# A change to a kernel

A Trainium2 kernel in raw Bass. Each change is traced through the code before it is run; then its result is given, and at the end why.

## The inputs

From the reference program:

~~~python
D_MODEL = 1024
BATCH = 1
SEQ = 512
DEPTH = 1
MIX_WIDTH = D_MODEL
ATTN_WIDTH = MIX_WIDTH // 2
SSM_WIDTH = MIX_WIDTH - ATTN_WIDTH
HEAD_DIM = 64
N_HEADS = ATTN_WIDTH // HEAD_DIM
DILATED_BRANCHES = ((128, 1), (512, 4), (2048, 16))
BLOCK = 128
SSM_GROUP = 16
N_SSM_GROUPS = SSM_WIDTH // SSM_GROUP
STATE_DIM = 64
D_FF = 2816
IN_WIDTH = 3 * ATTN_WIDTH + SSM_WIDTH
NORM_EPS = 1e-6
DT_MIN = 1e-3
DT_MAX = 1e-1
DEPTH_2 = 2
D_MIX = D_MODEL
D_POOL = D_MIX // 2
D_HGRN = D_MIX - D_POOL
POOL_WINDOWS = (2, 4, 8, 16)
N_POOL_GROUPS = len(POOL_WINDOWS)
POOL_GROUP_DIM = D_POOL // N_POOL_GROUPS
HGRN_HEADS = 4
HGRN_HEAD_DIM = D_HGRN // HGRN_HEADS
CHUNK = 64
D_IN = D_POOL + 4 * D_HGRN
D_FF_2 = ((8 * D_MODEL // 3 + 127) // 128) * 128
ALPHA = (2.0 * DEPTH_2) ** 0.25
BETA = (8.0 * DEPTH_2) ** -0.25
LN_EPS = 1e-5
RMS_EPS = 1e-6
_drawn_inputs = setup_inputs
def setup_inputs(seed=0):
    out = dict(first_inputs(seed))
    for name, value in second_inputs(seed + 1).items():
        if name != "x":
            out[name + "_2"] = value
    return out
def setup_inputs(seed=0):
    import zlib
    import numpy as np
    out = dict(_drawn_inputs(seed))
    spreads = {}
    factors = {'a_re': 64.0,
     'b_glu': 8.0,
     'ffn2_post_g': 3.235,
     'pool_scale_2': 8.0,
     'hgrn_norm_g_2': 24.543,
     'b_re': 2.845,
     'b_im': 2.882,
     'c_re': 2.846,
     'c_im': 2.725}
    for name, (base, spread) in spreads.items():
        noise = np.random.default_rng([zlib.crc32(name.encode()), seed]).standard_normal(out[name].shape)
        drawn = base * np.exp(spread * noise) if base else spread * noise
        out[name] = __import__('jax').numpy.asarray(drawn.astype(out[name].dtype))
    for name, factor in factors.items():
        out[name] = (out[name] * factor).astype(out[name].dtype)
    return out
~~~

## The kernel

This version passes the check below. Parts that the changes do not touch are left out, as marked.

~~~python
import math
import concourse.bass as bass
from concourse import mybir
P = 128
T = 512
D = 1024
KD = D // P
NF = 2816 // P
F32 = mybir.dt.float32
F32R = mybir.dt.float32r
U8 = mybir.dt.uint8
ALU = mybir.AluOpType
ACT = mybir.ActivationFunctionType
AX_X = mybir.AxisListType.X
MUL, ADD, SUB = ALU.mult, ALU.add, ALU.subtract
# ... lines 16 to 36 left out
PAIRED = ("a0", "b0", "a1", "b1")
N_PAIRS = (NF // 2 - 1) * 4
HALF = T // 2
KEPT = 4
# ... lines 41 to 45 left out
START = {}
# ... lines 47 to 53 left out
    START[_name] = _at
# ... lines 55 to 57 left out
def stream_plan():
    plan = []
    def groups(name, cols):
        for k in range(KD):
            plan.extend((n, k, c) for n, c in zip(name, cols))
    def halves(name, between=lambda: None):
        plan.extend((name, k, c) for c in range(4) for k in range(4))
        between()
        plan.extend((name, 4 + k, c) for c in range(4) for k in range(4))
# ... lines 67 to 72 stand in the diff
    ffn_in("f1_in", "f1_in", NF)
    rows("f1_out", NF, KD)
    for cols in ((12, 13, 14, 15), (8, 9, 10, 11), (0, 1, 4, 5), (2, 3, 6, 7)):
        groups(("mix_in",) * 4, cols)
    halves("mix_out", lambda: rows("glu", 4, 4))
    ffn_in("f2_in", "f2_in", NF)
# ... lines 79 to 92 stand in the diff
    plan = []
    for l in range(2):
        for n in (1, 2):
            for j in range(2, NF, 2):
                for k in range(4):
                    for kk, jj in ((k, j + 1), (k + 4, j + 1), (k, j), (k + 4, j)):
                        plan.extend((f"{m}{n}_{l}", kk, jj) for m in ("gate", "up"))
    return plan
class Tally:
    def then_inc(self, *a):
        return self
# ... lines 104 to 119 left out
    def done(self, name, *keys, empties=()):
        n = self.count[name] = self.count.get(name, 0) + 1
        if self.counting:
            for key in keys:
                assert key not in self.value, key
                self.value[key] = (name, n)
            for use in empties:
                self.emptied.setdefault(use, []).append((name, n))
        return self.sem(name), 1
    def at(self, key):
        if self.counting:
            return None, 0
        name, n = self.value[key]
        return self.sem(name), n
# ... lines 134 to 139 left out
class Banks:
# ... lines 141 to 143 left out
        self.before = {}
# ... lines 145 to 156 left out
    def let_go(self, use):
        self.held.discard(self.of[use])
def build(nc, x_d, w_d, pair_d, cst_d, s5_d, att_d, msk_d, out_d):
    n_units = w_d.shape[0]
    S = Steps(nc)
    B = Banks()
    top = [1152]
    def at(name, shape, dt, offset=None):
        size = math.prod(shape[1:]) * (1 if dt == U8 else 4)
        if offset is None:
            offset = top[0]
            top[0] += (size + 31) // 32 * 32
        return nc.alloc_sbuf_tensor_at(name, list(shape), dt, offset=offset)
# ... lines 170 to 199 left out
    cb = at("cb", [P, 4, T], F32)
# ... lines 201 to 222 left out
    Al, o_al = ar("Al", [P, NF, T], F32R)
    Af, _ = ar("Af", [P, NF, T], F32, o_al)
    Ah, o_ah = ar("Ah", [P, NF, T], F32R)
    Y, _ = ar("Y", [P, KD, T], F32)
    o_t = o_ah + KEPT * T * 4
    TF, _ = ar("TF", [P, 2, 4, 4, HALF], F32R, o_t)
# ... lines 229 to 231 left out
    praw = [ar(f"praw{i}", [P, 16, P], F32, o)[0] for i, o in enumerate(raw_at)]
# ... lines 233 to 238 left out
    PT, _ = ar("PT", [P, 4, T], F32)
# ... lines 240 to 245 left out
    XS, _ = ar("XS", [P, 64, 2, 16], F32)
# ... lines 247 to 256 left out
    FT, _ = ar("FT", [P, 4, T], F32)
    TT, _ = ar("TT", [P, 4 * T], F32)
# ... lines 259 to 263 left out
    PA, _ = ar("PA", [P, 2, 16 + T], F32)
# ... lines 265 to 268 left out
    def bank(use):
        return bank_t[B.of.get(use, 0)]
# ... lines 271 to 274 left out
    def f32(ap):
        return ap.bitcast(F32)
    landed = [S.sem(f"weights{i}") for i in range(NS)]
    pair_in = [S.sem(f"pairs{i}") for i in range(4)]
# ... lines 279 to 290 left out
    def pair_slots(v):
        li, s = divmod(v, N_PAIRS)
        q = START[PAIRED[li]] // 16 % 2
        return (2, q, 3, 1 - q)[s % 4], (2, q, 1 - q)[s % 3]
    def row_done(st, k):
        return ("x", "f2", k) if st == "a0" else ("X", BEFORE[st], k)
    def pair_landings(v):
        return sum(pair_slots(i)[0] == pair_slots(v)[0] for i in range(v + 1))
    def tensor_program(pe):
        pos = [0]
        def tile(n=1):
            u, t = divmod(pos[0], 8)
            while u in BLANK:
                pos[0] += 8
                u, t = divmod(pos[0], 8)
            if pos[0] == 0:
                pe.wait_ge(*S.at("first lo"))
            if pos[0] == 4 or u and t == 0:
                pe.wait_ge(*S.at(("lo", u)))
            pos[0] += n
            ends = (("unit", u),) if t + n == 8 else ()
            h = u % NS
            return whi[:, h, t * P:(t + n) * P], wlo[:, h, t * P:(t + n) * P], ends
        def open_bank(use, hold=False):
            B.take(use, hold) if S.counting else None
            for sem, n in S.empty(B.before[use]):
                pe.wait_ge(sem, n)
            return bank(use)
# ... lines 319 to 321 left out
        def mm3(b, sh, sl, mh, ml, start, stop, keys):
            pe.matmul(b, sh, mh, start=start, stop=False)
            pe.matmul(b, sl, mh, start=False, stop=False)
            signal(pe.matmul(b, sh, ml, start=False, stop=stop), keys)
        def gemm_group(use, fresh, keys=(), mid=None, idle=0, moving=(Hh, Hl), keep=False):
            mh, ml = moving
            B.take((use, 0), True), B.take((use, 1), True), B.take((use, 2), True), B.take((use, 3), True)
            bs = [bank((use, i)) for i in range(4)]
            tiles = [None] * 4
            keep_on(open_bank((use, 0)), idle)
            for i in range(4):
                hi, lo, ends = tiles[i] = tile()
# ... lines 334 to 341 left out
            for i in range(4):
                hi, lo, ends = tiles[i]
# ... lines 344 to 346 left out
            for k in range(1, KD):
                last = k == KD - 1
                if fresh and k < FIRST:
                    pe.wait_ge(*S.at(("Hh", fresh, k)))
                    for i in range(4):
                        hi, lo, ends = tiles[i] = tile()
# ... lines 353 to 355 left out
                    for i in range(4):
                        hi, lo, ends = tiles[i]
                        signal(pe.matmul(bs[i][:, :], hi, ml[:, k, :], start=False, stop=False), ends)
                else:
# ... lines 360 to 362 left out
                    for i in range(4):
                        hi, lo, ends = tile()
# ... lines 365 to 371 left out
        def gemm_tokens(use, toks, fresh, mid, idle=0, moving=(Hh, Hl)):
            mh, ml = moving
            B.take((use, 0), True), B.take((use, 1), True), B.take((use, 2), True), B.take((use, 3), True)
            bs = [bank((use, i)) for i in range(4)]
            keep_on(open_bank((use, 0)), idle)
            for k in range(KD):
                hi, lo, ends = tile(4)
# ... lines 379 to 394 left out
        def row(use, nk, mh, ml, hk, lk, fresh, keys=(), mid=None):
            b = open_bank(use, True)
            for k in range(nk):
                hi, lo, ends = tile()
# ... lines 399 to 406 left out
        def half_rows(st, hk, lk, mid=None):
            mh, ml = hi_lo.get(st, (Hh, Hl))
            for nb in range(4):
                b = open_bank((st, "row", nb), True)
                for k in range(4):
                    hi, lo, ends = tile()
# ... lines 413 to 418 left out
        def rest_rows(st, hk, lk, mid=None):
            mh, ml = hi_lo.get(st, (Hh, Hl))
            for nb in range(4):
                b = bank((st, "row", nb))
                for k in range(4, 8):
                    hi, lo, ends = tile()
# ... lines 425 to 441 left out
        def col_sums(src, b, first, keys, perm=False):
# ... lines 443 to 463 left out
        def rms_mid(st, perm=False):
# ... lines 465 to 470 left out
        def pair_group(st, j):
            v0 = PAIRED.index(st) * N_PAIRS + (j - 2) * 2
            use = (st, j)
            half = [slice(0, HALF), slice(HALF, T)]
            for k in range(4):
                v = v0 + k
                raw, hi = pair_slots(v)
# ... lines 478 to 499 left out
            for i in range(7):
                B.let_go((use, i))
        def ffn(st, rms, idle):
            if st in PAIRED:
# ... lines 504 to 510 left out
        def bank_squares(st, k):
            if 0 < k < KD - 1 and S.counting:
                B.take((st, "square", k))
        def out_rms(st, rows):
            for nb in rows:
                bank_squares(st, nb)
            post_norm(st)
        def post_norm(st):
# ... lines 519 to 526 stand in the diff
        def out_ln(st, nk, rows):
            for nb in rows(ln_mid(st, nk)):
                late = nk == KD
                if nb == 3 + late:
                    for k in range(4 + late):
# ... lines 532 to 535 left out
            if last:
                for k in range(LAST, KD):
                    B.take((st, "centred", k), True)
            def centred(k, part):
                b = bank((st, "centred", k))
                if part == 0:
                    for sem, n in S.empty(B.before[(st, "centred", k)]):
# ... lines 543 to 583 left out
        def mixer_1():
# ... lines 585 to 678 left out
            def gelu(pair):
                bs = [open_bank(("gelu", 2 * pair + e)) for e in range(2)]
# ... lines 681 to 708 left out
        def mixer_2(st):
# ... lines 710 to 800 left out
            for g in range(4):
                b = open_bank((st, "pool", g))
                hi, lo, ends = tile(5 if g == 3 else 1)
# ... lines 804 to 841 left out
    def scalar_program(act):
        next_hi = [0]
        def hi_to(tile, end=n_units - 1):
            while next_hi[0] <= min(tile // 8 + AHEAD, end):
                hi(next_hi[0])
        def hi(u):
# ... lines 848 to 851 left out
            act.activation(whi[:, u % NS, :], wraw[:, u % NS, :], ACT.Copy).then_inc(*S.done("weights_hi", ("hi", u)))
        def pair_hi(v):
            raw, hi_slot = pair_slots(v)
            s = v % N_PAIRS
            u0 = START[PAIRED[v // N_PAIRS]] // 8
            act.wait_ge(pair_in[raw], 16 * pair_landings(v))
            if s == 0:
                act.wait_ge(*S.at(row_done(PAIRED[v // N_PAIRS], KD - 1)))
            elif s < 3:
                act.wait_ge(*S.at(("unit", u0 + 2 * s - 1)))
            else:
# ... lines 863 to 868 stand in the diff
        def table(func):
            act.activation(epsc[:, 3:4], epsc[:, 0:1], func)
        def split_hi(st, k, src, scale=1.0):
            act.activation(hi_lo.get(st, (Hh, Hl))[0][:, k, :], src, ACT.Copy, scale=scale).then_inc(
                *S.done("moving_hi", ("Hh", st, k)))
# ... lines 874 to 894 left out
        def rms_mid(st, k, n=4):
# ... lines 896 to 899 left out
            if k == KD - 1:
# ... lines 901 to 905 left out
                act.activation(Rb[:, :], bank((st, "rms"))[:, :], ACT.Copy).then_inc(
                    *S.done("scales", ("Rb", st), empties=[(st, "rms")]))
        def scale_x(st):
            for k in range(KD):
                act.wait_ge(*S.at(("Hl", st, k)))
                act.activation(X[:, k, :], X[:, k, :], ACT.Copy, scale=ALPHA).then_inc(
                    *S.done("scales", ("X scaled", st, k)))
        def ffn(st, rms, arena_free, side=None, tmp_free=()):
            for j in range(0, NF, 2):
# ... lines 915 to 925 left out
                for i in range(2):
# ... lines 927 to 930 left out
                    else:
                        if j:
                            act.wait_ge(*S.at(("product", st, j - 2 + i)))
# ... lines 934 to 940 left out
                for i in range(2):
                    act.wait_ge(*S.at(("product", st, j + i)))
                    act.activation(Ah[:, j + i, :], tmp[2 + i][:, :], ACT.Copy).then_inc(
# ... lines 944 to 946 left out
        def ffn_pairs(st, arena_free, tmp_free):
            p = START[st]
            u0 = p // 8
            v0 = PAIRED.index(st) * N_PAIRS
            for k in range(KD):
                hi_to(p + 4 * k + 3, u0 + 3)
            for k in range(4):
                act.wait_ge(*S.at(("T sums", st, k)))
                act.activation(TF[:, 0, :, k, :], Tf[:, :, k, :], ACT.Copy).then_inc(*S.done("moving_hi", ("TF hi", st, k)))
# ... lines 956 to 962 left out
            pair_hi(v0 + 2)
            for key in arena_free:
                act.wait_ge(*S.at(key))
            for i in range(2):
                act.wait_ge(*S.at(("product", st, i)))
                act.activation(Ah[:, i, :], tmp[2 + i], ACT.Copy).then_inc(*S.done("moving_hi", ("Ah", st, i)))
            for j in range(2, NF, 2):
                for k in range(4):
                    s = 2 * (j - 2) + k
                    if 0 < s < N_PAIRS - 2:
                        pair_hi(v0 + s + 2)
                    elif s >= N_PAIRS - 2:
                        hi(u0 + 4 + s - N_PAIRS + 2)
                    if k == 0 and j > 2:
                        silu_pair(st, j - 2)
                    if j == 2:
                        scale_rows(st, 2 * k)
                        scale_rows(st, 2 * k + 1)
# ... lines 981 to 991 stand in the diff
            act.activation(X[:, k, :], X[:, k, :], ACT.Copy, scale=ALPHA).then_inc(
                *S.done("scales", ("X scaled", st, k)))
        def silu_pair(st, j):
            act.wait_ge(*S.at(("blocks", st, j)))
            act.activation(cb[:, :, 0:HALF], cb[:, :, 0:HALF], ACT.Silu).then_inc(*S.done("silu", ("silu", st, j)))
        def split_a(st, j):
            act.wait_ge(*S.at(("product", st, j)))
            act.activation(Ah[:, j, :], Af[:, j, :], ACT.Copy).then_inc(*S.done("moving_hi", ("Ah", st, j)))
        def late_a(st):
# ... lines 1001 to 1008 stand in the diff
            for sem, n in S.empty(B.before.get((st, "square", k))):
                act.wait_ge(sem, n)
            act.activation(bank((st, "square", k))[:, :], src, ACT.Square).then_inc(
                *S.done("squares", ("square", st, k)))
        def out_rms(st, nk, ends, y_free, before):
            for nb in range(KD):
                if st == "f1" and nb == TURN:
                    for q in range(1, 8, 2):
                        hi_to(ends[nb - 1] + 2 * q + 4)
                        turn_w(q)
                hi_to(ends[nb] - 1)
                row = bank((st, "row", nb))[:, :]
                act.wait_ge(*S.at(("full", (st, "row", nb))))
                if nb == KD - 1:
                    table(ACT.Sqrt)
                    act.wait_ge(*S.at(("full", (before, "cols"))))
                    act.activation(sq[:, :], row, ACT.Square).then_inc(*S.done("squares", ("sq", (st, "post"))))
# ... lines 1026 to 1028 left out
                act.activation(Y[:, nb, :], row, ACT.Copy).then_inc(
                    *S.done("rows_out", ("Y", st, nb), empties=[(st, "row", nb)]))
# ... lines 1031 to 1052 left out
        def out_ln(st, nk, ends, then, li, acc_free, used):
            late = nk == KD
            for nb in range(KD):
                if nb == 3 + late:
# ... lines 1057 to 1061 left out
                    act.activation(MUb[:, :], bank((st, "mu"))[:, :], ACT.Copy).then_inc(
# ... lines 1063 to 1085 left out
            for k in range(KD):
# ... lines 1087 to 1095 left out
                if k == 0 and not then:
                    act.wait_ge(*S.at(("full", (st, "second scale"))))
                    act.activation(Rb[:, :], bank((st, "second scale"))[:, :], ACT.Copy).then_inc(
# ... lines 1099 to 1129 left out
        def mixer_1():
# ... lines 1131 to 1252 left out
            ends = [p + 32 + 4 * (nb + 1) if nb < 4 else p + 48 + KD * (nb - 3) for nb in range(KD)]
            out_rms("m1o", KD, ends, [("Hl", "m1o", 7), ("full", ("glu", 3))], "m1")
            post_norm("m1o", "f2", "g_f2pre", "recurrence")
        def mixer_2(l, st, arena_free, before):
# ... lines 1257 to 1261 left out
            for h in range(4):
                b = bank(((st, "f"), h))
                act.activation(FT[:, h, :], b[:, :], ACT.Sigmoid).then_inc(*S.done("silu", ("FT raw", st, h)))
# ... lines 1265 to 1270 left out
            for h in range(4):
                act.activation(QP[:, h, :], bank(((st, "q"), h))[:, :], ACT.Copy, scale=P ** -0.5).then_inc(
# ... lines 1273 to 1276 left out
            for m in range(4):
                act.activation(V2[:, m, :], bank(((st, "v"), m))[:, :], ACT.Copy).then_inc(
# ... lines 1279 to 1283 left out
            for g in range(4):
                act.activation(U3[:, g, 16:16 + T], bank(((st, "u"), g))[:, :], ACT.Copy).then_inc(
                    *S.done("rows_out", ("U3", st, g), empties=[((st, "u"), g)]))
            def far(n):
                for h in range(4):
# ... lines 1289 to 1296 left out
                    ins.then_inc(*S.done("rows_out", ("far", st, n, h), empties=[use]))
            def outputs(h):
                use = (st, "outputs", h)
                act.wait_ge(*S.at(("full", use)))
                act.activation(Oh[:, h, :], bank(use)[:, :], ACT.Copy).then_inc(*S.done("rows_out", ("Oh raw", st, h)))
# ... lines 1302 to 1309 left out
            def pooled_split(g):
# ... lines 1311 to 1313 left out
                act.activation(Ph[:, g, :], tmp[g][:, :], ACT.Copy).then_inc(*S.done("moving_hi", ("Ph", st, g)))
# ... lines 1315 to 1334 left out
                    head_cols(2)
                elif k == 7:
                    head_cols(3)
            p = START[st + " out"]
            so = st + "o"
# ... lines 1340 to 1346 stand in the diff
                    *S.done("silu", ("Sg", st, h), empties=[((st, "g"), h)]))
            for h in range(4):
# ... lines 1349 to 1360 stand in the diff
        act.activation(whi[:, 0, 0:512], wraw[:, 0, 0:512], ACT.Copy).then_inc(*S.done("weights_hi", "first hi"))
        for k in range(KD):
            act.wait_ge(x_in[k], 16)
            pre_norm("f1", "g_f1pre", k, None)
            if k == 0:
                act.wait_ge(*S.at("eps"))
                act.wait_ge(landed[0], 16)
                act.activation(whi[:, 0, 512:1024], wraw[:, 0, 512:1024], ACT.Copy).then_inc(
# ... lines 1369 to 1382 left out
        for l in range(2):
            a, h, b = f"a{l}", f"h{l}", f"b{l}"
            ffn_pairs(a, (("post a", "f2"), ("full", ("f2", "row", 7))) if l == 0 else
                      (("X", "b0", 7), ("full", ("b0", "row", 7))), ("last product", "b0" if l else "f2"))
# ... lines 1387 to 1389 left out
            mixer_2(l, h, ("full", (a, "row", 7)), a)
# ... lines 1391 to 1393 left out
    def vector_program(dve):
        next_lo = [0]
        slot_of = {}
        def lo_to(tile, end=n_units - 1):
            while next_lo[0] <= min(tile // 8 + AHEAD, end):
                lo(next_lo[0])
        def lo(u):
            next_lo[0] = u + 1
            if u in pool_lo or u in BLANK:
                return
# ... lines 1404 to 1415 stand in the diff
        def ffn_pairs(st, arena_free):
            p = START[st]
            u0 = p // 8
# ... lines 1419 to 1430 stand in the diff
                dve.tensor_tensor(tmp[2 + i], bank(((st, 0), 2 + i))[:, :], tmp[i], MUL).then_inc(
                    *S.done("gates", ("product", st, i), empties=[((st, 0), 2 + i)]))
            for key in arena_free:
                dve.wait_ge(*S.at(key))
            for i in range(2):
                dve.wait_ge(*S.at(("Ah", st, i)))
# ... lines 1437 to 1442 stand in the diff
                    if 0 < s < N_PAIRS - 2:
# ... lines 1444 to 1456 stand in the diff
            c11, c12, c21, c22, u2 = cb[:, 0, :], cb[:, 1, :], cb[:, 2, :], cb[:, 3, :], tmp[4][:, :]
            dve.wait_ge(*S.at(("first product", st, j)))
            dve.wait_ge(*S.at(("full", ((st, j), 3))))
            dve.tensor_tensor(u2, b(3), c11, ADD).then_inc(*S.done("blocks", ("u2", st, j), empties=[((st, j), 3)]))
            dve.wait_ge(*S.at(("u2", st, j)))
            dve.tensor_tensor(c11, b(1), c11, ADD).then_inc(*S.done("blocks", ("c11", st, j), empties=[((st, j), 1)]))
            dve.wait_ge(*S.at(("full", ((st, j), 4))))
            dve.tensor_tensor(c21, b(4), u2, SUB).then_inc(*S.done("blocks", ("w", st, j)))
            dve.wait_ge(*S.at(("w", st, j)))
            dve.tensor_tensor(c21, b(2), c21, ADD).then_inc(*S.done("blocks", ("c21", st, j), empties=[((st, j), 2)]))
            dve.wait_ge(*S.at(("full", ((st, j), 5))))
            dve.tensor_tensor(c12, b(5), u2, ADD).then_inc(*S.done("blocks", ("u4", st, j), empties=[((st, j), 5)]))
            dve.wait_ge(*S.at(("u4", st, j)))
            dve.tensor_tensor(c22, b(4), c12, SUB).then_inc(*S.done("blocks", ("c22", st, j), empties=[((st, j), 4)]))
            dve.wait_ge(*S.at(("full", ((st, j), 6))))
            dve.wait_ge(*S.at(("c22", st, j)))
            dve.tensor_tensor(c12, b(6), c12, ADD).then_inc(*S.done("blocks", ("blocks", st, j), empties=[((st, j), 6)]))
        def product(st, j):
            dve.wait_ge(*S.at(("silu", st, j)))
            last = ((("last product", st, 0), ("last product", st, 1)) if j == NF - 2 else ())
            dve.tensor_tensor(Af[:, j:j + 2, :].rearrange("p j (h t) -> p (j h) t", h=2), cb[:, :, HALF:T], cb[:, :, 0:HALF],
                              MUL).then_inc(*S.done("gates", ("product", st, j), ("product", st, j + 1), *last))
        def split_a(st, j):
            dve.wait_ge(*S.at(("Ah", st, j)))
# ... lines 1481 to 1492 stand in the diff
            if scale is None:
                ins = dve.tensor_tensor(ml[:, k, :], src, f32(mh[:, k, :]), SUB)
            else:
                ins = dve.scalar_tensor_tensor(ml[:, k, :], src, scale, f32(mh[:, k, :]), MUL, SUB)
            ins.then_inc(*S.done("moving_lo", ("Hl", st, k), empties=empties))
# ... lines 1498 to 1508 left out
        def ffn(st, rms, arena_free, side=None):
            for j in range(0, NF, 2):
                p = START[st] + j // 2 * 4 * KD
                for k in range(KD):
                    lo_to(p + 4 * k + 3)
# ... lines 1514 to 1520 left out
                if rms:
                    if j == 0:
                        dve.wait_ge(*S.at(("Rb", st)))
                    for i in range(2):
                        if j:
                            dve.wait_ge(*S.at(("product", st, j - 2 + i)))
                        dve.tensor_tensor(tmp[i][:, :], gate[i], Rb[:, :], MUL).then_inc(
                            *S.done("gates", ("gate in", st, j + i), empties=[((st, j), i)]))
                for i in range(2):
                    dve.wait_ge(*S.at(("gate" if rms else "silu", st, j + i)))
                    if j:
                        dve.wait_ge(*S.at(("Al", st, j - 2 + i)))
# ... lines 1533 to 1538 left out
                for i in range(2):
                    dve.wait_ge(*S.at(("Ah", st, j + i)))
                    dve.tensor_tensor(Al[:, j + i, :], tmp[2 + i][:, :], f32(Ah[:, j + i, :]), SUB).then_inc(
# ... lines 1542 to 1544 left out
        def add_square(st, k, tag):
# ... lines 1546 to 1551 left out
            dve.tensor_tensor(acc[:, :], bank((st, "square", k))[:, :], acc[:, :], ADD).then_inc(
# ... lines 1553 to 1562 left out
        def add_before(st, k):
            if 0 < k < KD - 1:
# ... lines 1565 to 1567 left out
                dve.tensor_tensor(acc[:, :], tmp[k % 4][:, :], acc[:, :], ADD).then_inc(*S.done("sums", *keys))
        def post_norm(st, then, post_g, pre_g):
# ... lines 1570 to 1573 left out
            for j in range(2):
                for sem, n in S.empty(B.before.get((st, "x", j))):
# ... lines 1576 to 1580 left out
            for k in range(KD):
# ... lines 1582 to 1588 left out
                dve.scalar_tensor_tensor(X[:, k, :], bk[:, :], post_g(k), X[:, k, :], MUL, ADD).then_inc(
# ... lines 1590 to 1624 left out
                dve.scalar_tensor_tensor(Y[:, nb, :], bank((st, "row", nb))[:, :], half, X[:, nb, :], MUL, ADD).then_inc(
                    *S.done("rows", ("Y", st, nb), empties=[(st, "row", nb)]))
# ... lines 1627 to 1929 left out
        def mixer_2(l, st):
# ... lines 1931 to 1945 left out
            def decays(li):
# ... lines 1947 to 1964 left out
                dve.tensor_tensor(q4[:, :, 1, :], q4[:, :, 1, :], Tm[:, :, 0:1].to_broadcast([P, nb, m]), MUL).then_inc(
                    *S.done("decays", ("QP", st, li)))
            def level(li):
                if li == 6:
                    decays(7)
                for h in range(4):
# ... lines 1971 to 1976 left out
                    if not li:
                        dve.tensor_tensor(view, src, ident.unsqueeze(1).to_broadcast([P, 4, P]), MUL).then_inc(
# ... lines 1979 to 1995 left out
            def pooled(g):
# ... lines 1997 to 2000 left out
                dve.scalar_tensor_tensor(tmp[g][:, :], src[:, 16:16 + T], 1.0 / w, U3[:, g, 16:16 + T], MUL, SUB).then_inc(
# ... lines 2002 to 2005 left out
                dve.tensor_tensor(tmp[g][:, 0:16], sq[:, 16 * g:16 * g + 16], U3[:, g, 16:32], SUB).then_inc(
                    *S.done("rows", ("pooled", st, g)))
            def pooled_split(g):
                dve.wait_ge(*S.at(("Ph", st, g)))
                dve.tensor_tensor(Pl[:, g, :], tmp[g][:, :], f32(Ph[:, g, :]), SUB).then_inc(
# ... lines 2011 to 2053 left out
                elif k == 7:
                    head_norm(2)
                    head_cols(3)
            p = START[st + " out"]
            so = st + "o"
# ... lines 2059 to 2065 stand in the diff
                dve.wait_ge(*S.at(("Oh", st, h)))
                dve.scalar_tensor_tensor(tmp[h][:, :], Oh[:, h, :], c("hg", l), Sg[:, h, :], MUL, MUL).then_inc(
# ... lines 2068 to 2079 stand in the diff
        dve.wait_ge(*S.at("first hi"))
        dve.tensor_tensor(wlo[:, 0, 0:512], wraw[:, 0, 0:512], f32(whi[:, 0, 0:512]), SUB).then_inc(
            *S.done("weights_lo", "first lo"))
        for k in range(KD):
            split_lo("f1", k, X[:, k, :], c("g_f1pre", k))
            if k == 0:
                dve.wait_ge(*S.at(("hi", 0)))
                dve.tensor_tensor(wlo[:, 0, 512:1024], wraw[:, 0, 512:1024], f32(whi[:, 0, 512:1024]), SUB).then_inc(
# ... lines 2088 to 2103 left out
        for l in range(2):
            a, h, b = f"a{l}", f"h{l}", f"b{l}"
            ffn_pairs(a, (("full", ("f2", "row", 7)),) if l == 0 else (("full", ("b0", "row", 7)),))
# ... lines 2107 to 2112 left out
    def gpsimd_program(pool):
        def lo(u):
            if u in pool_lo:
                pool.wait_ge(*S.at(("hi", u)))
                pool.tensor_tensor(wlo[:, u % NS, :], wraw[:, u % NS, :], f32(whi[:, u % NS, :]), SUB).then_inc(
# ... lines 2118 to 2128 stand in the diff
            pool.wait_ge(*S.at(("third sum", v)))
            pool.tensor_tensor(raw[:, 14:16, :], raw[:, 12:14, :], raw[:, 6:8, :], ADD).then_inc(
                *S.done("pool_pairs", ("sums", v)))
        def token_sums(st):
            a, b = slice(0, HALF), slice(HALF, T)
            for k in range(4):
# ... lines 2135 to 2138 left out
                pool.tensor_tensor(Tf[:, 2, k, :], X[:, k, b], X[:, 4 + k, b], SUB).then_inc(
                    *S.done("pool_pairs", ("T third", st, k)))
                pool.tensor_tensor(Tf[:, 0, k, :], X[:, k, a], X[:, k, b], SUB)
                pool.wait_ge(*S.at(("T third", st, k)))
                pool.tensor_tensor(Tf[:, 1, k, :], Tf[:, 2, k, :], X[:, k, a], SUB).then_inc(
                    *S.done("pool_pairs", ("T second", st, k)))
                pool.wait_ge(*S.at(("T second", st, k)))
                pool.tensor_tensor(Tf[:, 3, k, :], Tf[:, 1, k, :], X[:, 4 + k, a], ADD).then_inc(
                    *S.done("pool_pairs", ("T sums", st, k)))
        def ffn_pairs(st):
            v0 = PAIRED.index(st) * N_PAIRS
            pair_sums(v0)
# ... lines 2151 to 2161 stand in the diff
                pool.tensor_tensor(tmp[j % 2][:, :], tmp[j % 2][:, :], Rb[:, :], MUL).then_inc(
                    *S.done("pool_gates", ("gate", st, j)))
        def out_ln(st, xs, zsum_free):
            pool.wait_ge(*S.at(("Y", st, 1)))
            pool.wait_ge(*S.at(zsum_free))
            pool.tensor_tensor(zsum[:, :], Y[:, 0, :], Y[:, 1, :], ADD).then_inc(*S.done("pool_sums", ("z", st, 1)))
            for nb in range(2, 7):
                if nb == (3 if st != xs + "o" else 4):
                    pool.wait_ge(*S.at(("mu", st)))
                    pool.wait_ge(*S.at(("X scaled", xs, KD - 1)))
                    for k in range(4, KD):
                        pool.tensor_tensor(X[:, k, :], X[:, k, :], MUb[:, :], SUB).then_inc(
                            *S.done("pool_rows", ("X shifted", st, k)))
# ... lines 2175 to 2177 left out
                pool.tensor_tensor(zsum[:, :], zsum[:, :], Y[:, nb, :], ADD).then_inc(*S.done("pool_sums", ("z", st, nb)))
        def powers(i, n):
            return pw[:, i, 0:n, :].rearrange("p m a -> p a m").unsqueeze(3).to_broadcast([P, 16, n, 16])
        def chans(ap, n):
            return ap.unsqueeze(2).to_broadcast([P, 16, n, 16])
# ... lines 2183 to 2187 left out
        def s5_tables():
# ... lines 2189 to 2201 left out
            for i in range(2):
                pool.wait_ge(*S.at(("Al", "f1", NF - 2 + i)))
# ... lines 2204 to 2220 left out
        def mixer_1():
            pool.wait_ge(*S.at(("post a", "f1")))
            pool.wait_ge(*S.at(("full", ("f1", "row", 7))))
            pool.memset(XS[:, 0, :, :], 0.0).then_inc(*S.done("s5_pool", "first state"))
            pool.wait_ge(*S.at(("full", ("turn u", 3))))
            pool.memset(W3[:, :, :], 0.0).then_inc(*S.done("s5_pool", "toeplitz zero"))
            pool.wait_ge(*S.at("first state"))
# ... lines 2228 to 2232 left out
            for j in range(63):
                xj = XS[:, j, :, :].rearrange("p a b -> p (a b)").unsqueeze(1).to_broadcast([P, 2, 32])
                pool.tensor_tensor(st, xj, M, MUL).then_inc(*S.done("s5_pool", ("state product", j)))
                pool.wait_ge(*S.at(("state product", j)))
                pool.tensor_tensor(XS[:, j + 1, :, :], st[:, :, 0:16], FS[:, j, :, :], ADD).then_inc(
# ... lines 2238 to 2240 left out
                pool.tensor_tensor(XS[:, j + 1, :, :], XS[:, j + 1, :, :], st[:, :, 16:32], ADD).then_inc(
# ... lines 2242 to 2247 left out
        def mixer_2(st, a):
            pool.wait_ge(*S.at(("X", a, KD - 1)))
            pool.memset(U3[:, :, 0:16], 0.0)
            pool.memset(PA[:, :, 0:16], 0.0).then_inc(*S.done("pool_rows", ("margins", st)))
# ... lines 2252 to 2309 left out
    def sync_program(sp):
# ... lines 2311 to 2321 left out
        def load_pairs(st):
            u0 = START[st] // 8
            for s in range(N_PAIRS):
                v = PAIRED.index(st) * N_PAIRS + s
                raw = pair_slots(v)[0]
# ... lines 2327 to 2393 left out
    S.counting = False
    S.count = {}
# ... lines 2396 to 2429 left out
def kernel(**inputs):
# ... lines 2431 to 2449 left out
    plan = stream_plan()
# ... lines 2451 to 2453 left out
    for i, at in enumerate(plan):
# ... lines 2455 to 2457 left out
    plan = pair_plan()
# ... lines 2459 to 2503 left out
~~~

## The check

Each version is built for the chip and then run in the instruction-level simulator with its race detector on. The run must end, and the outputs must be finite and agree with the reference within bounds. A version can fail by a data race, a semaphore race, a deadlock, NaN or inf, wrong values, a read of memory that it has not written, or a refusal by the build. The simulator fills memory that was never written with NaN and refuses most reads of bytes that still belong to an earlier tile.

## Change 1, to the kernel above

~~~diff
--- before.py
+++ after.py
@@ -67,6 +67,9 @@
         plan.extend((name, k, c) for c in range(4, KD) for k in range(KD))
     def rows(name, nk, nn):
         plan.extend((name, k, c) for c in range(nn) for k in range(nk))
+    def two_rows(name):
+        plan.extend((name, k, c) for k in range(NF) for c in range(2))
+        plan.extend((name, k, c) for c in range(2, KD) for k in range(NF))
     def ffn_in(gate, up, base):
         for j in range(0, NF, 2):
             groups((gate, gate, up, up), (j, j + 1, base + j, base + j + 1))
@@ -79,14 +82,14 @@
     rows("f2_out", NF, KD)
     for l in range(2):
         groups((f"gate1_{l}",) * 2 + (f"up1_{l}",) * 2, (0, 1, 0, 1))
-        rows(f"down1_{l}", NF, KD)
+        two_rows(f"down1_{l}")
         for c in (8, 4, 12, 0, 16):
             groups((f"in_{l}",) * 4, range(c, c + 4))
         plan.extend((f"pool{g}_{l}", 0, 0) for g in range(4))
         plan.extend([None] * 12)
         halves(f"out_{l}")
         groups((f"gate2_{l}",) * 2 + (f"up2_{l}",) * 2, (0, 1, 0, 1))
-        rows(f"down2_{l}", NF, KD)
+        two_rows(f"down2_{l}")
     assert len(plan) == N_TILES
     return plan
 def pair_plan():
@@ -519,8 +522,23 @@
             rms_cols((st, "post"))
             spread(0, (st, "post rms"), ("spread", (st, "post")), 3)
             B.take((st, "x", 0)), B.take((st, "x", 1))
+        def two_rows(st):
+            bs = [open_bank((st, "row", nb), True) for nb in range(2)]
+            for k in range(NF):
+                pe.wait_ge(*S.at(("Ah", st, k)))
+                pe.wait_ge(*S.at(("Al", st, k)))
+                for nb in range(2):
+                    hi, lo, ends = tile()
+                    mm3(bs[nb][:, :], hi, lo, Ah[:, k, :], Al[:, k, :], k == 0, k == NF - 1,
+                        ends + ((("full", (st, "row", nb)),) if k == NF - 1 else ()))
+            for nb in range(2):
+                B.let_go((st, "row", nb))
         def ffn_out_rows(st, mid=None):
-            for nb in range(KD):
+            if st in PAIRED:
+                two_rows(st)
+                yield 0
+                yield 1
+            for nb in range(2 if st in PAIRED else 0, KD):
                 row((st, "row", nb), NF, Ah, Al, ("Ah", st), ("Al", st), nb == 0, (),
                     (lambda k: mid(k, nb)) if mid is not None else None)
                 yield nb
@@ -863,6 +881,8 @@
                 act.wait_ge(*S.at(("pair unit", v - 3)))
             act.activation(phi[hi_slot][:, 0:6, :], praw[raw][:, 2:8, :], ACT.Copy).then_inc(
                 *S.done("weights_hi", ("pair hi", v)))
+            if s % 4 == 1 and s > 1:
+                first_product(PAIRED[v // N_PAIRS], s // 4 * 2)
             act.wait_ge(*S.at(("sums", v)))
             act.activation(phi[hi_slot][:, 6:14, :], praw[raw][:, 8:16, :], ACT.Copy).then_inc(
                 *S.done("weights_hi", ("sum hi", v)))
@@ -981,11 +1001,12 @@
                     if j == 4 and k == 1:
                         for i in range(2, KEPT):
                             split_a(st, i)
-                    if k == 3:
-                        act.wait_ge(*S.at(("full", ((st, j), 0))))
-                        act.wait_ge(*S.at(("product", st, j - 1)))
-                        act.activation(cb[:, 0, :], bank(((st, j), 0))[:, :], ACT.Copy).then_inc(
-                            *S.done("rows_out", ("first product", st, j), empties=[((st, j), 0)]))
+            first_product(st, NF - 2)
+        def first_product(st, j):
+            act.wait_ge(*S.at(("full", ((st, j), 0))))
+            act.wait_ge(*S.at(("product", st, j - 1)))
+            act.activation(cb[:, 0, :], bank(((st, j), 0))[:, :], ACT.Copy).then_inc(
+                *S.done("rows_out", ("first product", st, j), empties=[((st, j), 0)]))
         def scale_rows(st, k):
             act.wait_ge(*S.at(("Hl", st, k)))
             act.wait_ge(*S.at(("T sums", st, 3)))
@@ -1001,8 +1022,9 @@
             p = START[st + " out"]
             act.wait_ge(*S.at(("full", (st, NF - 2))))
             for j in range(KEPT, NF):
-                hi_to(p + j)
-                if j == NF - 4:
+                if j > 9:
+                    hi_to(p + 2 * j - 16)
+                if j == 9:
                     silu_pair(st, NF - 2)
                 split_a(st, j)
         def square(st, k, src):
@@ -1340,7 +1362,7 @@
             for g in range(4):
                 act.wait_ge(*S.at(("full", (st, "pool", g))))
                 split_hi(so, g, bank((st, "pool", g))[:, :], c("pool_scale", 4 * l + g))
-            hi_to(p + 3)
+            hi_to(p + 15)
             act.wait_ge(*S.at(("full", (st, "g"))))
             for h in range(4):
                 act.activation(Sg[:, h, :], bank(((st, "g"), h))[:, :], ACT.Silu).then_inc(
@@ -1349,12 +1371,12 @@
                 act.wait_ge(*S.at(("gated", st, h)))
                 split_hi(so, 4 + h, tmp[h][:, :])
                 if h == 1:
-                    hi_to(p + 4 + 7)
-            hi_to(p + 4 + 15)
-            ends = [p + 20 + 4 * (nb + 1) if nb < 4 else p + 36 + KD * (nb - 3) for nb in range(KD)]
+                    hi_to(p + 16 + 7)
+            hi_to(p + 16 + 15)
+            ends = [p + 32 + 4 * (nb + 1) if nb < 4 else p + 48 + KD * (nb - 3) for nb in range(KD)]
             out_ln(so, KD, ends, NEXT[st], 3 * l + 1, ("full", (st, "head cols", 2)), None)
         def row_ends(st):
-            return [START[st + " out"] + NF * (nb + 1) for nb in range(KD)]
+            return [START[st + " out"] + NF * (max(nb, 1 if st in PAIRED else 0) + 1) for nb in range(KD)]
         act.wait_ge(cst_in, 16)
         act.activation(identr[:, :], ident, ACT.Copy).then_inc(*S.done("scales", "identr"))
         act.wait_ge(first_in, 16)
@@ -1404,12 +1426,21 @@
             dve.wait_ge(*S.at(("hi", u)))
             dve.tensor_tensor(wlo[:, u % NS, :], wraw[:, u % NS, :], f32(whi[:, u % NS, :]), SUB).then_inc(
                 *S.done("weights_lo", ("lo", u)))
+        def two_sums(v):
+            raw = praw[pair_slots(v)[0]]
+            dve.wait_ge(pair_in[pair_slots(v)[0]], 16 * pair_landings(v))
+            dve.tensor_tensor(raw[:, 8:12, :].rearrange("p (f e) n -> p f (e n)", f=2),
+                              raw[:, 2:6, :].rearrange("p (f e) n -> p f (e n)", f=2),
+                              raw[:, 0:2, :].rearrange("p e n -> p (e n)").unsqueeze(1).to_broadcast([P, 2, 2 * P]),
+                              ADD).then_inc(*S.done("sums_two", ("two sums", v)))
         def pair_lo(v):
             raw, hi_slot = pair_slots(v)
             dve.wait_ge(*S.at(("pair hi", v)))
             dve.wait_ge(*S.at(("sums", v)))
             dve.tensor_tensor(plo[raw][:, 2:8, :], praw[raw][:, 2:8, :], f32(phi[hi_slot][:, 0:6, :]), SUB).then_inc(
                 *S.done("weights_lo", ("pair lo", v)))
+        def sum_lo(v):
+            raw, hi_slot = pair_slots(v)
             dve.wait_ge(*S.at(("sum hi", v)))
             dve.tensor_tensor(plo[raw][:, 8:16, :], praw[raw][:, 8:16, :], f32(phi[hi_slot][:, 6:14, :]), SUB).then_inc(
                 *S.done("weights_lo", ("sum lo", v)))
@@ -1419,12 +1450,17 @@
             v0 = PAIRED.index(st) * N_PAIRS
             for k in range(KD):
                 lo_to(p + 4 * k + 3, u0 + 3)
+            two_sums(v0)
             for k in range(4):
                 dve.wait_ge(*S.at(("TF hi", st, k)))
                 dve.tensor_tensor(TF[:, 1, :, k, :], Tf[:, :, k, :], f32(TF[:, 0, :, k, :]), SUB).then_inc(
                     *S.done("moving_lo", ("TF", st, k)))
             pair_lo(v0)
+            sum_lo(v0)
+            two_sums(v0 + 1)
             pair_lo(v0 + 1)
+            sum_lo(v0 + 1)
+            two_sums(v0 + 2)
             dve.wait_ge(*S.at(("full", (st, 0))))
             for i in range(2):
                 dve.wait_ge(*S.at(("silu", st, i)))
@@ -1437,6 +1473,8 @@
                 dve.tensor_tensor(Al[:, i, :], tmp[2 + i], f32(Ah[:, i, :]), SUB).then_inc(
                     *S.done("moving_lo", ("Al", st, i)))
             pair_lo(v0 + 2)
+            sum_lo(v0 + 2)
+            two_sums(v0 + 3)
             for j in range(2, NF, 2):
                 for k in range(4):
                     s = 2 * (j - 2) + k
@@ -1444,13 +1482,17 @@
                         pair_lo(v0 + s + 2)
                     elif s >= N_PAIRS - 2:
                         lo(u0 + 4 + s - N_PAIRS + 2)
+                    if k == 3:
+                        blocks(st, j)
+                    if 0 < s < N_PAIRS - 2:
+                        sum_lo(v0 + s + 2)
+                    if 0 < s < N_PAIRS - 3:
+                        two_sums(v0 + s + 3)
                     if k == 0 and j > 2:
                         product(st, j - 2)
                     if j == 4 and k == 1:
                         for i in range(2, KEPT):
                             split_a(st, i)
-                    if k == 3:
-                        blocks(st, j)
         def blocks(st, j):
             def b(i):
                 return bank(((st, j), i))[:, :]
@@ -1481,12 +1523,12 @@
             dve.tensor_tensor(Al[:, j, :], Af[:, j, :], f32(Ah[:, j, :]), SUB).then_inc(*S.done("moving_lo", ("Al", st, j)))
         def late_a(st):
             p = START[st + " out"]
-            for j in range(KEPT, NF):
-                lo_to(p + j)
-                if j == NF - 4:
+            for j in range(KEPT + 2, NF):
+                if j > 9:
+                    lo_to(p + 2 * j - 16)
+                if j == 9:
                     product(st, NF - 2)
-                if j % 3:
-                    split_a(st, j)
+                split_a(st, j)
         def split_lo(st, k, src, scale=None, empties=()):
             mh, ml = hi_lo.get(st, (Hh, Hl))
             dve.wait_ge(*S.at(("Hh", st, k)))
@@ -2059,7 +2101,7 @@
             dve.wait_ge(*S.at(("H free", st)))
             for g in range(4):
                 split_lo(so, g, bank((st, "pool", g))[:, :], c("pool_scale", 4 * l + g), [(st, "pool", g)])
-            lo_to(p + 3)
+            lo_to(p + 15)
             head_norm(3)
             for h in range(4):
                 dve.wait_ge(*S.at(("Sg", st, h)))
@@ -2068,12 +2110,12 @@
                     *S.done("gates", ("gated", st, h)))
                 split_lo(so, 4 + h, tmp[h][:, :])
                 if h == 1:
-                    lo_to(p + 4 + 7)
-            lo_to(p + 4 + 15)
-            ends = [p + 20 + 4 * (nb + 1) if nb < 4 else p + 36 + KD * (nb - 3) for nb in range(KD)]
+                    lo_to(p + 16 + 7)
+            lo_to(p + 16 + 15)
+            ends = [p + 32 + 4 * (nb + 1) if nb < 4 else p + 48 + KD * (nb - 3) for nb in range(KD)]
             out_ln(so, KD, ends, NEXT[st], st, 1.0, [], False)
         def row_ends(st):
-            return [START[st + " out"] + NF * (nb + 1) for nb in range(KD)]
+            return [START[st + " out"] + NF * (max(nb, 1 if st in PAIRED else 0) + 1) for nb in range(KD)]
         dve.wait_ge(cst_in, 16)
         dve.tensor_scalar(gh[:, 0:8], c("g_f1post"), 0.5, None, MUL)
         dve.tensor_scalar(gh[:, 8:16], c("g_f2post"), 0.5, None, MUL).then_inc(*S.done("columns", "half gains"))
@@ -2118,11 +2160,6 @@
                     *S.done("weights_lo_pool", ("lo", u)))
         def pair_sums(v):
             raw = praw[pair_slots(v)[0]]
-            pool.wait_ge(pair_in[pair_slots(v)[0]], 16 * pair_landings(v))
-            pool.tensor_tensor(raw[:, 8:12, :].rearrange("p (f e) n -> p f (e n)", f=2),
-                               raw[:, 2:6, :].rearrange("p (f e) n -> p f (e n)", f=2),
-                               raw[:, 0:2, :].rearrange("p e n -> p (e n)").unsqueeze(1).to_broadcast([P, 2, 2 * P]),
-                               ADD).then_inc(*S.done("pool_pairs", ("two sums", v)))
             pool.wait_ge(*S.at(("two sums", v)))
             pool.tensor_tensor(raw[:, 12:14, :], raw[:, 8:10, :], raw[:, 4:6, :], ADD).then_inc(
                 *S.done("pool_pairs", ("third sum", v)))
@@ -2151,11 +2188,10 @@
             token_sums(st)
             for s in range(1, N_PAIRS):
                 pair_sums(v0 + s)
-            for j in range(KEPT, NF):
-                if j % 3 == 0:
-                    pool.wait_ge(*S.at(("Ah", st, j)))
-                    pool.tensor_tensor(Al[:, j, :], Af[:, j, :], f32(Ah[:, j, :]), SUB).then_inc(
-                        *S.done("pool_rows", ("Al", st, j)))
+            for j in range(KEPT, KEPT + 2):
+                pool.wait_ge(*S.at(("Ah", st, j)))
+                pool.tensor_tensor(Al[:, j, :], Af[:, j, :], f32(Ah[:, j, :]), SUB).then_inc(
+                    *S.done("pool_rows", ("Al", st, j)))
         def gates(st):
             for j in range(NF):
                 pool.wait_ge(*S.at(("silu", st, j)))
~~~

### Trace

1. The diff, hunk by hunk.
- `stream_plan`: new `two_rows`; `down1_l` and `down2_l` order their first 44 tiles as k outer, c in 0..1.
- Tensor: `two_rows(st)` accumulates rows 0 and 1 in two PSUM banks; `ffn_out_rows` yields 0 and 1 afterwards.
- Scalar: `first_product` moves into `pair_hi` between the two halves, plus one call for j = 20; `late_a` paces `hi_to(p + 2 * j - 16)` and moves the last silu to j = 9; mixer_2 offsets and `row_ends` change.
- Vector: `two_sums` moves here on new semaphore `sums_two`; `pair_lo` splits off `sum_lo`; `blocks` moves earlier; `late_a` covers j = 6..21; same offsets.
- GpSimd: loses the first sum and its `pair_in` wait; makes `Al` for j = 4, 5 only.

2. Does the plan match PE consumption? `rows` gave 8 * 22 = 176 tiles. `two_rows` gives 44 + 6 * 22 = 176, so `assert len(plan) == N_TILES` holds. PE takes, per k, tile nb = 0 then nb = 1, as in the plan, then rows 2..7. Row 1 ends at tile 44 and row 2 at 66; `row_ends` gives 22 * (max(nb,1)+1) = 44, 44, 66. Agreement.

3. Are the two open accumulation groups safe? `open_bank(..., True)` holds each, so they are different banks. The Trainium skill's PSUM page limits a `first_mm` clear to its own 2 KiB bank, so k = 0 of row 1 does not disturb row 0. `start` is k == 0 and only the third product of k = 21 carries stop. Each bank sees its own 66 matmuls. `open_bank` waits for the previous use's empties; those can be j = 20 banks, which `blocks(st, 20)` and `first_product(st, 20)` empty without needing any output row. Closed.

4. Who calls `first_product`, and how often? Condition `s % 4 == 1 and s > 1`: s = 5 gives j = 2, s = 9 gives 4, s = 37 gives 18. Pair s = 39 is the last, so j = 20 comes from the explicit call. Ten calls, one per j, no duplicate key. At s = 5 the wait on `("product", st, 1)` is met by the early gates, before the loop.

5. Does the first trip deadlock? Before the loop Vector runs two_sums 0, pair_lo 0, sum_lo 0, two_sums 1, pair_lo 1, sum_lo 1, two_sums 2. GpSimd does sums 0, token sums, then sums 1, 2. Vector's two_sums 2 precedes its product waits. Could landing of pair 2 need a product? Scalar's `pair_hi(v0 + 2)` also waits for it, before its own waits on products, and `tmp[2 + i]` is still read afterwards, so raw slot 3 is not that storage. The load's waits are in lines left out. Two_sums 3 follows pair 2; its slot 1-q needs the start units finished, and Vector has passed `("full", (st, 0))` by then.

6. Middle trip, step index i = 4n + 3 (k = 3 of j). Vector: pair_lo(4n+5), blocks(j), sum_lo(4n+5), two_sums(4n+6). pair_lo needs `("pair hi", 4n+5)`, which Scalar issues ahead of `first_product(j)`, and sums(4n+5), whose two_sums was issued at i = 4n+2. Blocks waits for first product(j), which waits for PE at pair 4n+3; its low parts were made at i = 4n+1. Scalar then waits for sums(4n+5), already fed. No cycle. At the next i, Scalar needs sums(4n+6), fed after blocks; Vector's product(j) needs the silu, which follows that `pair_hi`. Chain open-ended, no loop.

7. Does two_sums(i+3) wait too far ahead? There are four raw slots, `(2, q, 3, 1 - q)[s % 4]`, so pair i+3 reuses the slot of i-1. If i-1 = 4n, PE needs banks freed by blocks of the preceding group, done at i = 4n-1. Closed. Last: `s < N_PAIRS - 3` ends at s = 36, giving pair 39. All of 0..39 have their sums. At i = 39 blocks(20) waits for Scalar's call after the loop; Scalar's last loop trip needs only hi(u0+5), ordered before it as before.

8. Is there a race on raw slots? two_sums writes raw 8:12 after `pair_in` reaches 16 * landings. The earlier occupant's `sum hi` was waited for by Vector in sum_lo. GpSimd reads raw 4:8, which the DMA wrote; it waits for `("two sums", v)`, raised by Vector after its own `pair_in` wait, so the landing is covered transitively. `pair_lo` may overwrite raw 2:8 if plo shares the memory, but waits for `("sums", v)`, which follows both GpSimd sums. `sum_lo` waits for `sum hi`. For the first pairs of a stage, freedom of raw 8:16 rests on load waits that are left out; the removed code also took its order from `pair_in`, though on another queue, so that alone does not prove the move.

9. Is cb safe? Scalar writes cb[:,0] after `("product", st, j - 1)`. Vector then waits for it before writing the other quarters. silu(j) follows blocks(j), product(j) follows silu. Closed.

10. Are all `Al` made? 0, 1 early; 2, 3 at j = 4, k = 1; 4, 5 on GpSimd after the `Ah` wait; 6..21 on Vector. Each once. product(20) is issued at j = 9 on Vector, after the silu at Scalar's j = 9; Scalar first needs product 20 at j = 20. TF begins at Ah row 4; `late_a` still waits for the `full` of group 20 before writing there.

11. Can weight pacing hang? PE needs tile 2k+1 at k. Scalar at j = 21 asks for p + 26, unit 3 plus AHEAD, then out_ln asks for p + 43. NS and AHEAD are left out. Supposing 4 and 3, the j = 18 request needs output unit 1 freed, k up to 7, and 5 + 3 = 8 needs unit 4 freed, k up to 19; those splits are issued already. No cycle found.

12. Mixer_2 offsets. Plan: 4 pool tiles, 12 None, then halves. If `START` is at the pool tiles, halves begin at p + 16; first half ends at p + 32, row nb < 4 ends at p + 32 + 4 * (nb + 1), later rows at p + 48 + 8 * (nb - 3). New formula exact; the old one was 12 tiles behind and leaned on AHEAD. Does asking earlier hang? p + 15 comes after the pool waits, so the pool unit is freed. p + 31 comes after all `so` splits, so PE can run the first half.

13. `two_rows` drops `mid` for rows 0 and 1. The body of `ln_mid` is left out; the visible hook acts from `nb == 3 + late`, and GpSimd's subtraction of the mean also starts at row 3. No printed dependency on rows 0 and 1 is lost.

14. Operand legality: two_sums reads SBUF from partition 0 on both inputs, writes F32 SBUF, broadcasts a stride-0 dimension of 2 over 256 elements. VectorE takes it. No new storage.

15. No fault is established. The riskiest new access is Vector's write of raw 8:12 three pairs ahead; `dve.wait_ge(pair_in[...], 16 * pair_landings(v))` together with the earlier `sum hi` wait closes it within a stage. What remains is unseen load waits and `ln_mid`. The forecast is a pass.

Verdict before the run: it passes the check (chance of passing: 80 in 100).

### Result

The version passed the check. It also gave the right result on a Trainium2 chip.

## Why change 1 passed

A near version deadlocked:

~~~text
DeadlockException: Deadlock detected!
simulate(): machine quiescent with 56 timeline(s) still parked — deadlock:
  core 0 I-20488: parked on SemWait { wait: SyncWait { sync_type: semaphore, id: 151, ant_name: Some("pool_pairs"), wait_mode: sem_ge_imm, wait_value: Some(18), wait_reg: None }, receive_overhead_ns: 8 }
  core 0 I-24196: parked on SemWait { wait: SyncWait { sync_type: semaphore, id: 129, ant_name: Some("moving_hi"), wait_mode: sem_ge_imm, wait_value: Some(93), wait_reg: None }, receive_overhead_ns: 7 }
[cut]
~~~

From that version to this one:

~~~diff
--- before.py
+++ after.py
@@ -1461,4 +1461,5 @@
             pair_lo(v0 + 1)
             sum_lo(v0 + 1)
+            two_sums(v0 + 2)
             dve.wait_ge(*S.at(("full", (st, 0))))
             for i in range(2):
@@ -1472,5 +1473,4 @@
                 dve.tensor_tensor(Al[:, i, :], tmp[2 + i], f32(Ah[:, i, :]), SUB).then_inc(
                     *S.done("moving_lo", ("Al", st, i)))
-            two_sums(v0 + 2)
             pair_lo(v0 + 2)
             sum_lo(v0 + 2)
~~~

The pass rests on where `two_sums(v0 + 2)` stands in Vector's `ffn_pairs`. Scalar's `pair_hi(v0 + 2)` waits on `("sums", v)` before Scalar issues the `Ah` copies of rows 0 and 1. Those sums come from GpSimd, which now waits on `("two sums", v)`, raised by Vector. In the passing version Vector issues `two_sums(v0 + 2)` before `dve.wait_ge(*S.at(("full", (st, 0))))`, so nothing in the chain depends on `Ah`.

The near version issues it only after the `Al` subtractions of rows 0 and 1, behind `dve.wait_ge(*S.at(("Ah", st, i)))`. The cycle is: Scalar waits for the sums, GpSimd waits for the first sum, Vector waits for `Ah`, and `Ah` stands later in Scalar's program.

The message fits. The printed `pool_pairs` increments for the first stage are 2 for pair 0, 12 for `token_sums`, 2 for pair 1 and 2 for pair 2, so 18 is the sums of pair 2. The wait on `moving_hi` 93 is likely Vector's `Ah` wait; the base count is not printed. The rule, that a queue blocked on a wait cannot reach its later instructions, comes from the code and the message. Before the change GpSimd made this sum itself after `pair_in`, so Vector's position did not matter. The near version was not run on a chip.

The trace in hindsight. The forecast was right. Step 5 decided it: "Vector's two_sums 2 precedes its product waits", with Scalar's `pair_hi(v0 + 2)` placed before Scalar's own product waits. It did not name the `Ah` wait that would close the cycle. Step 15 ranked the write of raw 8:12 as riskiest, while the near version broke on issue order.

Recounted: 176 tiles, 66 matmuls per bank, ten `first_product` calls, last sum for pair 39, and the `p + 16` offsets all hold. Step 11 rested on supposed values of NS and AHEAD; steps 5 and 8 on unprinted load waits and storage; step 13 on `ln_mid`. The pass settles those doubts for the simulator's check; the chip run gave the right result.

To carry over. When a producer step moves to another engine's in-order program, find the first consumer that blocks on it and check that the new position comes before every wait on something that the blocked engine issues later, above all in the prologue before the loop.
